# A change to a kernel

A Trainium2 kernel in Tile. Each change is traced through the code before it is run; then its result is given, and at the end why.

## The inputs

From the reference program:

~~~python
D_MODEL = 1024
BATCH = 1
SEQ = 256
DEPTH = 1
MEM_LEN = 256
D_MIX = D_MODEL
SSD_DIM = D_MIX // 2
SSD_HEAD_DIM = 64
SSD_HEADS = SSD_DIM // SSD_HEAD_DIM
SSD_GROUPS = 2
SSD_STATE = 64
CONV_K = 4
CHUNK = 128
SB_DIM = D_MIX - SSD_DIM
SB_HEAD_DIM = 64
SB_HEADS = SB_DIM // SB_HEAD_DIM
Q_BLOCK = 128
XA_HEADS = 4
XA_HEAD_DIM = 128
XA_DIM = XA_HEADS * XA_HEAD_DIM
D_FF = 4 * D_MODEL
EPS = 1e-5
GN = SSD_GROUPS * SSD_STATE
CONV_DIM = SSD_DIM + 2 * GN
IN_DIM = SSD_DIM + CONV_DIM + SSD_HEADS + 3 * SB_DIM
DEPTH_2 = 2
N_MIXERS = 2
N_CONV_LAYERS = (DEPTH_2 + N_MIXERS - 1) // N_MIXERS
N_NSA_LAYERS = DEPTH_2 // N_MIXERS
CONV_WIDTH = 31
N_HEADS = 16
HEAD_DIM = 64
N_KV = 4
GROUP = N_HEADS // N_KV
ROT_DIM = HEAD_DIM // 4
ROPE_THETA = 500000.0
CMP_LEN = 32
CMP_STRIDE = 16
CMP_HIDDEN = 256
SEL_LEN = 64
SEL_TOPK = 16
WINDOW = 512
D_FF_2 = 2816
FFN_CONV_WIDTH = 3
EPS_2 = 1e-6
PROJ_SIZES = (N_HEADS * HEAD_DIM,) + (N_KV * HEAD_DIM,) * 6 + (3 * N_HEADS,)
def setup_inputs(seed=0):
    out = dict(first_inputs(seed))
    for name, value in second_inputs(seed + 1).items():
        if name != "x":
            out[name + "_2"] = value
    return out
def setup_inputs(seed=0):
    import zlib
    import numpy as np
    out = dict(_drawn_inputs(seed))
    spreads = {}
    factors = {'conv_b': 3.416,
     'ssd_norm_g': 4.237,
     'sb_norm_g': 4.076,
     'norm_xa_g': 8.0,
     'norm_mem_g': 8.0,
     'norm_ff_g': 3.09,
     'conv_b_pw1_2': 3.88,
     'conv_ln_b_2': 4.075,
     'nsa_q_norm_2': 8.0,
     'nsa_kc_norm_2': 8.0,
     'nsa_ks_norm_2': 8.0,
     'nsa_kw_norm_2': 8.0,
     'nsa_pe_k_2': 8.0,
     'ffn_b_dw_2': 4.377}
    for name, (base, spread) in spreads.items():
        noise = np.random.default_rng([zlib.crc32(name.encode()), seed]).standard_normal(out[name].shape)
        drawn = base * np.exp(spread * noise) if base else spread * noise
        out[name] = __import__('jax').numpy.asarray(drawn.astype(out[name].dtype))
    for name, factor in factors.items():
        out[name] = (out[name] * factor).astype(out[name].dtype)
    return out
~~~

## The kernel

This version passes the check below. Parts that the changes do not touch are left out, as marked.

~~~python
import math
from contextlib import ExitStack
import numpy as np
import concourse.bass as bass
import concourse.tile as tile
from concourse import mybir
from concourse._compat import with_exitstack
F32 = mybir.dt.float32
F32R = mybir.dt.float32r
BF = mybir.dt.bfloat16
AF = mybir.ActivationFunctionType
ALU = mybir.AluOpType
AX = mybir.AxisListType
P = 128
T = 256
D = 1024
ND = 8
# ... lines 18 to 22 left out
NC4 = 8
NT2 = 8
NT1 = 4
FRONT_ORDER = "D0 X2 Z0 Q0 S0 X0 W0 Z1 W1 b0 L0 u2 u4 X1 u1 Q1 u0 Q2 L1 T0 E0 B0 G0 T1 u3 Y0 W4 G1 Y1 y0 b4 W2 W5 Q3 b1 W3 b2 V0 W6 y1 n0 W7 b3 b6 V1 b5 O1 b7 O3 O0 O2 a0 s0 N0 q0 w0 q1 o0 w1 w2 o1 w3 o2 o3"
NSA_ORDER = "W1 K1 W0 R1 G0 K0 H0 g0 p0 h0 R0 H1 n0 r0 C0 p1 n1 w0 h1 V0 w1 V1 c0 t0 r1 c1 p2 C1 u0 t1 n2 w2 r2 u1 c2 w3 o0 p3 t2 w4 o1 n3 u2 t3 r3 w5 o2 w6 o3 t4 c3 w7 t5 t6 o4 o5 u3 t7 o6 o7"
# ... lines 28 to 183 left out
def _offsets(items):
    o, out = 0, {}
    for name, n, *_ in items:
# ... lines 187 to 190 left out
_CONS = [("ident", P), ("ones", P), ("eps", 4), ("strict", P), ("tri", P), ("negtri", P), ("negone", P), ("blk", P), ("rot", P),
         ("cos", T), ("sin", T), ("cmpadd", 64), ("cmpmul", 64), ("pad", 2), ("sbmask", P), ("cmask", P)]
_COFF, _CN = _offsets(_CONS)
def _constants():
# ... lines 195 to 200 left out
    c["strict"] = i > j
    c["tri"] = i <= j
    c["negtri"] = -1.0 * (i >= j)
# ... lines 204 to 227 left out
    return np.concatenate([np.asarray(c[n], np.float32) for n, _ in _CONS], axis=1)
# ... lines 229 to 232 left out
def kernel_body(ctx: ExitStack, tc: tile.TileContext, x: bass.AP, mem: bass.AP, stream: bass.AP,
                           vecs: bass.AP, cons: bass.AP, out: bass.AP):
    nc = tc.nc
    cpool = ctx.enter_context(tc.tile_pool(name="cpool", bufs=1))
    wpool = ctx.enter_context(tc.tile_pool(name="wpool", bufs=1))
    apool = ctx.enter_context(tc.tile_pool(name="apool", bufs=1))
    spool = ctx.enter_context(tc.tile_pool(name="spool", bufs=2))
# ... lines 240 to 247 left out
    def mm(ps, l, r, start, stop, **kw):
        pe.matmul(ps, l, r, start=start, stop=stop, skip_group_check=True, **kw)
    masks = _COFF["sbmask"][0]
    ct = cpool.tile([P, masks], F32, name="ct")
    vt = cpool.tile([P, _VN], F32, name="vt")
    first = _COFF["strict"][0]
    idle = spool.tile([P, 2, T], BF, tag="t2", name="idle", bufs=NT2)
# ... lines 255 to 259 left out
    for key, width, _ in _PLAN:
# ... lines 261 to 265 left out
    def load_tokens(name, j):
        t = spool.tile([P, 2, T], F32, tag="t2", name="xin", bufs=NT2)
# ... lines 268 to 271 left out
    def con(name):
        o, n = _COFF[name]
        return ct[:, o:o + n]
# ... lines 275 to 277 left out
    ident, ones = con("ident"), con("ones")
    eps1, eps2, one, eps12 = (con("eps")[:, i:i + 1] for i in range(4))
# ... lines 280 to 284 left out
    def chunk(key, n):
# ... lines 286 to 288 left out
        act.activation(hi[:, :width], raw[:, :width], AF.Copy)
# ... lines 290 to 300 left out
    def up_pair(key, j, xs, mid=None):
        ps = up_bank([P, 2, T], "ps_" + key)
        if not any(x is xs for x in fed):
            fed.append(xs)
            ws = [chunk((key, 2 * j + i), P) for i in range(2)]
            for kt in range(0, ND, 2):
                for i in range(2):
                    for k in (kt, kt + 1):
                        mm_b(ps[:, i, :], ws[i], k, slice(None), xs, k, k == 0 and i == 0, k == ND - 1)
# ... lines 310 to 312 left out
        for i in range(2):
# ... lines 314 to 316 left out
            for kt in range(ND):
                mm_b(ps[:, i, :], w, kt, slice(None), xs, kt, kt == 0 and i == 0, kt == ND - 1)
        return ps
    def wide_pair(key, j, xs):
        ps = [bank([P, 2, T], "ps_" + key) for bank in (up_bank, ms_bank)]
# ... lines 322 to 338 left out
    def joined(dst, ps):
        act.activation(dst, ps[:, 1, :], AF.Copy)
# ... lines 341 to 356 left out
    class Acc:
# ... lines 358 to 360 left out
        def part(self, b, ws, xs, kx, last):
            for i in range(2):
                o = 2 * b + i
                for kt in range(2):
                    mm_b(self.b[b][:, i, :], ws[kt], 0, slice(P * o, P * o + P), xs, kx + kt,
# ... lines 366 to 375 left out
    def split(xs, sl, src):
        act.activation(xs.h[sl], src, AF.Copy)
        dve.tensor_sub(xs.l[sl], src, xs.h[sl].bitcast(F32))
    def pair_tile():
        t = apool.tile([P, ND, 2, T], F32R, tag="x", name="x", bufs=2)
# ... lines 381 to 383 left out
    def u_tile():
        t = apool.tile([P, 2, 2, T], F32R, tag="c4", name="us", bufs=NC4)
        return W(t[:, 0], t[:, 1])
    def rs_of(ss, n, eps, name, rows=P):
        r = spool.tile([P, T], F32, tag="rs", name=name, bufs=3)
# ... lines 389 to 391 left out
    def rt(r):
        return r.row() if isinstance(r, Norm) else r
    def rb(r, n=2):
        return rt(r)[:, None, :].to_broadcast([P, n, T])
    def square_sum(pairs, gain=None):
        sq = []
        for p, h2 in enumerate(pairs):
            sq.append(spool.tile([P, 2, T], F32, tag="t2", name="sq", bufs=NT2))
# ... lines 400 to 411 left out
    class Norm:
        def __init__(self, gain, eps, name="x", n=ND):
            self.xs = pair_tile()
            self.gain, self.eps, self.n, self.rs, self.pairs = gain, eps, n, None, []
        def feed(self, p, h2):
            for i in range(2):
                g = vec(self.gain, 2 * p + i)
                s = (slice(None), 2 * p + i)
                act.activation(self.xs.h[s], h2[:, i, :], AF.Copy, scale=g)
                dve.scalar_tensor_tensor(self.xs.l[s], h2[:, i, :], g, self.xs.h[s].bitcast(F32),
                                         op0=ALU.mult, op1=ALU.subtract)
            self.pairs.append(h2)
        def row(self):
            if self.rs is None:
# ... lines 426 to 428 left out
                self.rs = rs_of(ss, P * self.n, self.eps, "rs")
            return self.rs
    def tok_col(row):
        row = rt(row)
        ps = ms_bank([P, 2], "ps_col")
# ... lines 434 to 437 left out
        return c
    def v_cols(key, j, xs, col, v, ws=()):
        ps = up_bank([P, 2, 256], "ps_v")
        for hf in range(2):
            w = ws[hf] if hf < len(ws) else chunk((key, 2 * j + hf), 256)
            for t in range(2):
                for kt in range(4):
                    mm_a(ps[:, t, :], xs, 4 * hf + kt, slice(P * t, P * t + P), w, kt, slice(None),
                         hf == 0 and kt == 0 and t == 0, hf == 1 and kt == 3)
        if isinstance(col, Norm):
            col = tok_col(col)
        for t in range(2):
            act.activation(v[:, t, 256 * j:256 * j + 256], ps[:, t, :], AF.Copy, scale=col[:, t:t + 1])
        return col
    def new_h(name="hT"):
        return apool.tile([P, ND, T], F32, tag="hT", name=name)
    def dump(h):
        for t in range(2):
            for q in range(4):
                ps = ms_bank([P, 256], "ps_t")
                for i in range(2):
                    pe.transpose(ps[:, P * i:P * i + P], h[:, 2 * q + i, P * t:P * t + P], ident)
                ot = spool.tile([P, 256], F32, tag="t2", name="ot", bufs=NT2)
                act.activation(ot, ps, AF.Copy)
                nc.sync.dma_start(out[0, P * t:P * t + P, 256 * q:256 * q + 256], ot)
    mn = Norm("g_mem", eps1)
    wxv = [chunk(("xv", 0), 256)]
    nc.scalar.dma_start(ct[:, :first], cons[:, :first])
    mem_in += [load_tokens("memT", j) for j in range(1, 4)]
    wxv.append(chunk(("xv", 1), 256))
    for j in range(4):
        mn.feed(j, mem_in[j])
    ms_ = mn.xs
    kv = apool.tile([P, 2, 4, T], F32, tag="b8", name="kv")
    kxT = kv[:, 0]
    vx = kv[:, 1].rearrange("p (a b) t -> p a (b t)", a=2)
    col = v_cols("xv", 0, ms_, mn, vx, wxv)
    v_cols("xv", 1, ms_, col, vx)
    hT = new_h()
    for j in range(4):
        load(hT[:, 2 * j:2 * j + 2, :].rearrange("p a t -> p (a t)"), ("xT", j))
    nm = Norm("g_mix", eps1)
    for j in range(4):
        nm.feed(j, hT[:, 2 * j:2 * j + 2, :])
    xs, rs = nm.xs, nm
    for j in range(2):
        ps = up_pair("xk", j, ms_)
        dve.tensor_mul(kxT[:, 2 * j:2 * j + 2, :], ps, rb(mn))
        if j == 0:
            nc.sync.dma_start(vt[:, 16:], vecs[:, 16:])
        else:
            nc.sync.dma_start(ct[:, first:], cons[:, first:masks])
            mt = spool.tile([P, 2, P], F32, tag="t1", name="mt", bufs=NT1)
            nc.sync.dma_start(mt, cons[:, masks:].rearrange("p (a b) -> p a b", a=2))
    identb = cpool.tile([P, P], BF, name="identb")
    dve.tensor_copy(identb, ident)
    sbm = cpool.tile([P, 3, P], BF, name="sbm")
    pool.memset(sbm, 0.0)
    dve.tensor_copy(sbm[:, 0, :], mt[:, 0, :])
    dve.tensor_copy(sbm[:, 2, :], mt[:, 0, :])
    cmb = cpool.tile([P, 2, P], BF, name="cmb")
    dve.tensor_copy(cmb, mt[:, 1:2, :].to_broadcast([P, 2, P]))
    def squares_four(y):
        sq = [spool.tile([P, 2, T], F32, tag="t2", name="sq", bufs=NT2) for _ in range(2)]
        for p in range(2):
            act.activation(sq[p], y[:, 2 * p:2 * p + 2, :], AF.Square)
        return folded(*sq)
    def norm_four(y, sq, gain, eps, dst, k0):
        ss = ms_bank([P, T], "ss4")
        mm(ss, ones, sq, True, True)
        r = rs_of(ss, 512, eps, "rs4")
        for i in range(4):
            dve.scalar_tensor_tensor(y[:, i, :], y[:, i, :], vec(gain, i), r, op0=ALU.mult, op1=ALU.mult)
            split(dst, (slice(None), k0 + i), y[:, i, :])
    def four(name):
        return apool.tile([P, 4, T], F32, tag="c4", name=name, bufs=NC4)
    xc4 = four("xc4")
    xbc = spool.tile([P, 2, T], F32, tag="bcm", name="xbc", bufs=1)
    xc = [xc4[:, i, :] for i in range(4)] + [xbc[:, i, :] for i in range(2)]
    dt = spool.tile([P, 2, 8], F32, tag="dt", name="dt", bufs=1)
# ... lines 518 to 525 stand in the diff
        xp = spool.tile([P, 2, T + 3], F32, tag="xpad", name="xpad", bufs=2)
        pool.memset(xp[:, :, 0:3], 0.0)
        dve.tensor_mul(xp[:, :, 3:], ps, rb(rs))
        for i in range(2):
            f = 2 * j + i
            act.activation(xc[f], xp[:, i, 3:], AF.Identity, scale=vec("conv_w", 4 * f + 3), bias=vec("conv_b", f))
            for k in range(3):
                dve.scalar_tensor_tensor(xc[f], xp[:, i, k:k + T], vec("conv_w", 4 * f + k), xc[f],
                                         op0=ALU.mult, op1=ALU.add)
    def dt_raw(_):
        wdt = chunk(("dt", 0), 8)
        pdt = ms_bank([8, T], "pdt")
        for kt in range(ND):
            mm_b(pdt, wdt, kt, slice(0, 8), xs, kt, kt == 0, kt == ND - 1)
        st["dtr"] = dtr = spool.tile([8, T], F32, tag="t1", name="dtr", bufs=NT1)
        dve.tensor_mul(dtr, pdt, rt(rs)[0:8])
        dve.tensor_scalar(dtr, dtr, vec("dt_b")[0:8], None, op0=ALU.add)
    def dt_steps(_):
        pdt2 = ms_bank([P, 2, 8], "pdt2")
        for t in range(2):
            pe.transpose(pdt2[:, t, :], st["dtr"][:, P * t:P * t + P], ident[0:8, 0:8])
        act.activation(dta, pdt2, AF.Abs)
        fn(dta, dta, AF.Exp, scale=-1.0)
        fn(dta, dta, AF.Ln, bias=one)
# ... lines 550 to 555 stand in the diff
        ps = up_pair("z", j, xs)
        dve.tensor_mul(st["zs"][:, 2 * j:2 * j + 2, :], ps, rb(rs))
    def silu(i):
        c2 = xbc if i == 2 else xc4[:, 2 * i:2 * i + 2, :] if i < 2 else st["zs"][:, 2 * i - 6:2 * i - 4, :]
        fn(c2, c2, AF.Silu)
    def xdt_of(c):
        if "xdt" not in st:
            st["xdt"] = apool.tile([P, 2, 8, 64], F32, tag="c4", name="xdt", bufs=NC4)
        ps = acc_bank([P, 8, 64], "xt")
        for f in range(4):
# ... lines 566 to 577 stand in the diff
        pe.transpose(pb, xc[4][:, 0:P], ident)
        bm = spool.tile([P, P], F32, tag="t1", name="bm", bufs=NT1)
        act.activation(bm, pb, AF.Copy)
        xds = spool.tile([P, 8, 64], F32, tag="t2", name="xds", bufs=NT2)
        dve.tensor_mul(xds, st["xdt"][:, 0], st["dec", 0][:, :, P - 1:P].to_broadcast([P, 8, 64]))
# ... lines 583 to 590 stand in the diff
            dve.tensor_copy(ab_[:, :, g, :], dta[:, 1, 4 * g:4 * g + 4, None].to_broadcast([P, 4, 64]))
        pe_ = acc_bank([P, 4, P], "eac")
        for j in range(4):
            mm(pe_[:, j, :], ab_[:, j].rearrange("p a b -> p (a b)"), con("tri"), j == 0, True)
        st["cme"] = cme = spool.tile([P, 4, P], F32, tag="t2", name="cme", bufs=NT2)
        fn(cme, pe_, AF.Exp)
        dve.tensor_mul(cme, cme, xc[5][:, None, P:T].to_broadcast([P, 4, P]))
    def grams(c):
        cb = spool.tile([P, 2, P], F32, tag="t1", name="cb", bufs=NT1)
        d = st["dec", c]
        for g in range(2):
            r = slice(64 * g, 64 * g + 64)
            pc = ms_bank([P, P], "pc")
            mm(pc, xc[4][r, P * c:P * c + P], xc[5][r, P * c:P * c + P], True, True)
            dve.tensor_mul(cb[:, g, :], pc, con("tri"))
        for g in range(2):
            dve.tensor_mul(d[:, 4 * g:4 * g + 4, :], d[:, 4 * g:4 * g + 4, :], cb[:, g:g + 1, :].to_broadcast([P, 4, P]))
    def scan(c):
        if not c:
            st["py"] = [acc_bank([P, 2, T], "py%d" % i) for i in range(2)]
        for hd in range(8):
            f, u = divmod(hd, 2)
            g = hd // 4
# ... lines 614 to 621 stand in the diff
        dve.tensor_mul(xc4[:, 2 * p:2 * p + 2, :], xc4[:, 2 * p:2 * p + 2, :], st["zs"][:, 2 * p:2 * p + 2, :])
        if p:
            st["sq"] = squares_four(xc4)
    def ssd_norm(_):
        norm_four(xc4, st["sq"], "g_ssd", eps1, ya, 0)
    def residual(acc, h, nm=None, bias=None):
        hn = h
        for p in range(4):
            s = slice(2 * p, 2 * p + 2)
            if bias is None:
                dve.tensor_add(hn[:, s, :], acc.b[p], h[:, s, :])
            else:
                for i in range(2):
                    dve.scalar_tensor_tensor(hn[:, 2 * p + i, :], acc.b[p][:, i, :], vec(bias, 2 * p + i),
                                             h[:, 2 * p + i, :], op0=ALU.add, op1=ALU.add)
            if nm is not None:
                nm.feed(p, hn[:, s, :])
        return hn
    def sb_value(j):
        if "v" not in st:
            st["v"] = apool.tile([P, 2, 512], F32, tag="c4", name="v1", bufs=NC4)
# ... lines 643 to 659 stand in the diff
        fn(ab, ab, AF.Exp, scale=-1.0)
        fn(ab, ab, AF.Ln, bias=one)
        sp = spool.tile([P, 3, P], F32, tag="sb_p", name="sb_p")
        dve.scalar_tensor_tensor(sp, ps, 0.0, ab, op0=ALU.max, op1=ALU.add)
        parts = W(*[spool.tile([P, 3, P], F32R, tag="t2", name="sb_" + p, bufs=NT2) for p in "hl"])
        split(parts, slice(None), sp)
        st["zt", hd] = ps, sp, parts
    def sb_breaks(hd):
        ps, sp, parts = st["zt", hd]
        mm(ps, negtri, parts.h, False, False)
        mm(ps, negtri, parts.l, False, False)
        mm(ps[:, 1, :], con("negone"), sp[:, 2, :], False, True)
        st["w", hd] = w = spool.tile([P, 3, P], F32, tag="t2", name="sb_w", bufs=NT2)
        fn(w, ps, AF.Exp)
    def sb_out(i):
        po = ms_bank([P, T], "po")
        for u in range(2):
            r = slice(64 * u, 64 * u + 64)
            c = slice(128 * i + 64 * u, 128 * i + 64 * u + 64)
            w = st["w", 2 * i + u]
            mm(po[r, :], st["v"][:, 0, c], w[:, 0:2, :], True, False)
            mm(po[r, P:T], st["v"][:, 1, c], w[:, 2, :], False, True)
        act.activation(st["oT"][:, i, :], po, AF.Copy)
    def wo_first(_):
        st["acc"] = Acc("wo")
        st["acc"].add(("wo", 0), ya, 0)
    def sb_squares(_):
        st["sq"] = squares_four(st["oT"])
    def mixed(_):
        norm_four(st["oT"], st["sq"], "g_sb", eps1, ya, 4)
        st["acc"].add(("wo", 2), ya, 2)
        st["acc"].last(("wo", 4), ya, 4, ya, 6)
        st["nm"] = Norm("g_xa", eps1)
        residual(st["acc"], hT, st["nm"])
    sc = 1.0 / math.sqrt(128.0)
    def xa_query(j):
        if not j:
            st["qx"], st["ox"] = four("qx"), pair_tile()
        ps = up_pair("xq", j, st["nm"].xs)
        dve.tensor_mul(st["qx"][:, 2 * j:2 * j + 2, :], ps, rb(st["nm"]))
    def xa_weights(hd):
        ps = acc_bank([P, 2, T], "xl")
        for t in range(2):
            mm(ps[:, t, :], st["qx"][:, hd, P * t:P * t + P], kxT[:, hd, :], t == 0, True)
        nmx = spool.tile([P, 2], F32, tag="nmx", name="nmx")
        dve.tensor_reduce(nmx, ps, axis=AX.X, op=ALU.max)
        dve.tensor_scalar(nmx, nmx, -sc, None, op0=ALU.mult)
        e = spool.tile([P, 2, T], F32, tag="t2", name="xe", bufs=NT2)
        sm = spool.tile([P, 2], F32, tag="xsm", name="xsm")
        for t in range(2):
            fn(e[:, t, :], ps[:, t, :], AF.Exp, bias=nmx[:, t:t + 1], scale=sc, accum_out=sm[:, t:t + 1])
        dve.reciprocal(sm, sm)
        for t in range(2):
            dve.tensor_scalar(e[:, t, :], e[:, t, :], sm[:, t:t + 1], None, op0=ALU.mult)
        st["e", hd] = e
    def xa_out(hd):
        e, ox = st["e", hd], st["ox"]
        pt = up_bank([P, 2, T], "xpt")
        for m in range(2):
            for t in range(2):
                pe.transpose(pt[:, m, P * t:P * t + P], e[:, t, P * m:P * m + P], ident)
        et = spool.tile([P, 2, T], F32, tag="t2", name="xet", bufs=NT2)
        act.activation(et, pt, AF.Copy)
        po = ms_bank([P, T], "xpo")
        for m in range(2):
            mm(po, vx[:, m, P * hd:P * hd + P], et[:, m, :], m == 0, m == 1)
        s = (slice(None), hd)
        act.activation(ox.h[s], po, AF.Copy)
        dve.tensor_sub(ox.l[s], po, ox.h[s].bitcast(F32))
    steps = {"X": xbc_pair, "D": dt_raw, "S": dt_steps, "Z": gate, "u": silu, "T": xdt_of, "L": decay, "B": state,
             "E": reads, "G": grams, "Y": scan, "y": gated, "n": ssd_norm, "V": sb_value, "Q": sb_query,
             "W": sb_weights, "b": sb_breaks, "O": sb_out, "s": sb_squares, "a": wo_first, "N": mixed,
             "q": xa_query, "w": xa_weights, "o": xa_out}
    for step in FRONT_ORDER.split():
        steps[step[0]](int(step[1]))
    ox = st["ox"]
    acc = Acc("xo")
    acc.last(("xo", 0), ox, 0, ox, 2)
    nm = Norm("g_ff", eps1)
    hT = residual(acc, hT, nm)
    xs, rs = nm.xs, nm
    acc = Acc("ff2")
    pend = None
    for j in range(NF1 // 2 + 1):
        if j < NF1 // 2:
            ps = wide_pair("ff1", j, xs)
            rt(rs)
            r = spool.tile([P, 2, T], F32, tag="t2", name="fr", bufs=NT2)
            for i in range(2):
                joined(r[:, i, :], ps[i])
            dve.scalar_tensor_tensor(r, r, 0.0, rb(rs), op0=ALU.max, op1=ALU.mult)
            u = spool.tile([P, 2, T], F32, tag="t2", name="fu", bufs=NT2)
            act.activation(u, r, AF.Square)
            us = u_tile()
            split(us, slice(None), u)
# ... lines 755 to 759 left out
    gg = cpool.tile([P, 8], F32, name="gg")
    ones_e = spool.tile([P, P], F32, tag="t1", name="ones_e", bufs=NT1)
    dve.tensor_scalar(ones_e, ones, EPS2, None, op0=ALU.mult)
    dve.tensor_mul(gg, vec("g_fin", 0, 8), vec("g_m0", 0, 8))
    class Norm2(Norm):
        def __init__(self):
            self.xs, self.rs, self.pairs = pair_tile(), None, []
        def feed(self, p, h2):
            for i in range(2):
                f = 2 * p + i
                act.activation(self.xs.h[:, f, :], h2[:, i, :], AF.Copy, scale=gg[:, f:f + 1])
                dve.scalar_tensor_tensor(self.xs.l[:, f, :], h2[:, i, :], gg[:, f:f + 1], self.xs.h[:, f, :].bitcast(F32),
                                         op0=ALU.mult, op1=ALU.subtract)
            self.pairs.append(h2)
        def row(self):
            if self.rs is None:
# ... lines 776 to 780 left out
                self.rs = rs_of(ssb, D, eps12, "rsb")
                self.ra = rs_of(ssa, D, eps1, "ra1")
            return self.rs
        def h(self):
            for f in range(ND):
                dve.scalar_tensor_tensor(hT[:, f, :], hT[:, f, :], vec("g_fin", f), self.ra, op0=ALU.mult, op1=ALU.mult)
    nm2 = nm = Norm2()
    hT = residual(acc, hT, nm)
    xs, rs = nm.xs, nm
    cv = {}
    def dft_load():
        raw, _ = raw_chunk(("dft", 0))
# ... lines 793 to 797 left out
        act.activation(hi[:, :512], raw[:, :512], AF.Copy)
# ... lines 799 to 801 left out
        cv["g"] = spool.tile([P, 2, P], F32, tag="rs", name="ginv", bufs=3)
        act.activation(cv["g"], raw[:, 512:768].rearrange("p (m n) -> p m n", m=2), AF.Copy)
        cv["v"] = apool.tile([P, 2, D], F32, tag="b8", name="spec")
        cv["raw"], cv["taps"] = raw, taps
    def tap_spectra(m, b):
        s = slice(512 * b, 512 * b + 512)
        ps = up_bank([P, 512], "ps_sp")
        mm(ps, cv["raw"][0:32, 768 + P * m:768 + P * m + P], cv["taps"][0:32, s], True, True)
        act.activation(cv["v"][:, m, s], ps, AF.Copy)
    def project(key):
        kind, b = key
        cv[key] = ps = [acc_bank([P, 512], "ps_pw%d" % t) for t in range(2)]
        cv["b", key] = bb = spool.tile([P, 512], F32, tag="bb", name="bb", bufs=2)
        off = offs["b_pw1", 0][0] + 512 * b + D * (kind == "g")
        row = stream[off:off + 512]
        nc.sync.dma_start(bb, bass.AP(row.tensor, row.offset, [[0, P], [1, 512]]))
        for k in range(4):
# ... lines 819 to 821 left out
            for t in range(2):
                for kt in range(2):
                    mm_a(ps[t], xs, 2 * k + kt, slice(P * t, P * t + P), w, kt, slice(None),
# ... lines 825 to 829 left out
    def biased(key, t):
        y = spool.tile([P, 512], F32, tag="t2", name="pw", bufs=NT2)
        dve.scalar_tensor_tensor(y, cv[key][t], cv["col"][:, t:t + 1], cv["b", key], op0=ALU.mult, op1=ALU.add)
# ... lines 833 to 837 left out
    def glu(b):
        if not b:
            ut = apool.tile([P, 2, 2, D], F32R, tag="x", name="ut", bufs=2)
            cv["u"] = W(ut[:, 0], ut[:, 1])
        for t in range(2):
            y = biased(("a", b), t)
            dve.tensor_mul(y, y, cv["s", b][t])
            split(cv["u"], (slice(None), t, slice(512 * b, 512 * b + 512)), y)
    def forward(b, t, banks):
        s = slice(512 * b, 512 * b + 512)
        u = cv["u"]
        for m in range(2):
# ... lines 850 to 855 left out
            q = apool.tile([P, 512], F32, tag="c4", name="sq", bufs=NC4)
            dve.scalar_tensor_tensor(q, ps, con("pad")[:, m:m + 1], cv["v"][:, m, s], op0=ALU.add, op1=ALU.mult)
# ... lines 858 to 863 left out
            cv["st", t] = spool.tile([P, 2, 6], F32, tag="bst", name="bst")
        dve.bn_stats(cv["st", t][:, b, :], ps)
    def normed(t):
# ... lines 867 to 871 left out
        dve.scalar_tensor_tensor(r[:, 1:2], mv[:, 0:1], -1.0, r[:, 0:1], op0=ALU.mult, op1=ALU.mult)
        for b in range(2):
            y = spool.tile([P, 512], F32, tag="t2", name="yn", bufs=NT2)
            if b == 1 - t:
                dve.tensor_scalar(y, cv["y", b, t], mv[:, 0:1], r[:, 0:1], op0=ALU.subtract, op1=ALU.mult)
# ... lines 877 to 885 left out
    def activated(p):
        y = spool.tile([P, 2, T], F32, tag="t2", name="ya", bufs=NT2)
        for i in range(2):
            f = 2 * p + i
            fn(y[:, i, :], cv["t", p][:, i, :], AF.Silu, scale=vec("ln_g", f), bias=vec("ln_b", f))
            split(ys, (slice(None), f), y[:, i, :])
# ... lines 892 to 925 left out
    xs, rs = nm.xs, nm
    def ffn_up(lay, j, xs, rs, us):
        wd, bd = "w_dw%d" % lay, "b_dw%d" % lay
        ps = wide_pair("up%d" % lay, j, xs)
        a = spool.tile([P, 2 + T], F32, tag="t1", name="fa", bufs=NT1)
        pool.memset(a[:, 0:2], 0.0)
        joined(a[:, 2:], ps[0])
        dve.tensor_mul(a[:, 2:], a[:, 2:], rt(rs))
        vv = spool.tile([P, T], F32, tag="t1", name="fv", bufs=NT1)
        joined(vv, ps[1])
        dve.tensor_mul(vv, vv, rt(rs))
        c = spool.tile([P, T], F32, tag="t1", name="fc", bufs=NT1)
        act.activation(c, a[:, 2:], AF.Identity, scale=vec(wd, 3 * j + 2), bias=vec(bd, j))
        for k in range(2):
            dve.scalar_tensor_tensor(c, a[:, k:k + T], vec(wd, 3 * j + k), c, op0=ALU.mult, op1=ALU.add)
        fn(c, c, AF.Silu)
        dve.tensor_mul(c, c, vv)
        split(us, (slice(None), j % 2), c)
    def conv_ffn(lay, xs, rs, add, last):
        n, u = NF2 // 2, {}
        for j in range(n + 1):
            if j < n:
                u[j] = u_tile()
                for i in range(2):
                    ffn_up(lay, 2 * j + i, xs, rs, u[j])
# ... lines 951 to 955 left out
    conv_ffn(0, xs, rs, lambda j, u: acc.add(("dn0", 2 * j), u, 0),
# ... lines 957 to 959 left out
    xs, rs = nm.xs, nm
    kh = apool.tile([P, 4, 2, T], F32R, tag="b8", name="kh")
    kl = [apool.tile([P, 2, 2, T], F32R, tag="c4", name="kl%d" % u, bufs=NC4) for u in range(2)]
    halves = (slice(0, 64), slice(64, 128))
    for u in range(2):
        pool.memset(kl[u][halves[1 - u]].bitcast(F32), 0.0)
    def head_norm(src, gain, y, n=2 * T):
        sq = spool.tile([P, 2, T], F32, tag="t2", name="hsq", bufs=NT2).rearrange("p a t -> p (a t)")[:, :n]
        act.activation(sq, src, AF.Square)
        ps = ms_bank([P, 2 * T], "hms")[:, :n]
        mm(ps, con("blk"), sq, True, True)
        fn(sq, ps, AF.Ln, bias=eps2)
        fn(sq, sq, AF.Exp, scale=-0.5)
        dve.scalar_tensor_tensor(y, src, vec(gain) if isinstance(gain, str) else gain, sq, op0=ALU.mult, op1=ALU.mult)
        return y
    def rope(y):
        pr = ms_bank([P, 2, T], "rot")
        mm(pr, con("rot"), y, True, True)
        t1 = spool.tile([P, 2, T], F32, tag="t2", name="rt", bufs=NT2)
        dve.tensor_mul(t1, pr, rb(con("sin")))
        t2 = spool.tile([P, 2, T], F32, tag="t2", name="rt2", bufs=NT2)
        dve.tensor_mul(t2, y, rb(con("cos")))
        dve.tensor_add(t1, t1, t2)
        return t1
    def windows(key, pen):
        ps = up_pair(key, 0, xs)
        kc = spool.tile([P, 2, T], F32, tag="t2", name="kc", bufs=NT2)
        dve.tensor_mul(kc, ps, rb(rs))
        x2 = apool.tile([P, 4, T], F32, tag="c4", name="x2", bufs=NC4)
        pool.dma_start(x2[0:64, 1:4:2, :], kc[64:128])
        pool.dma_start(x2[64:128, 0:3:2, 0:T - 1], kc[0:64, :, 1:])
        act.activation(x2[0:64, 0:3:2, :], kc[0:64], AF.Copy)
        act.activation(x2[64:128, 1:4:2, 0:T - 1], kc[64:128, :, 1:], AF.Copy)
        zf = apool.tile([P, 16, 4, 15], F32, tag="c4", name="zf", bufs=NC4)
        xw = x2.rearrange("p g (n m w) -> p m g n w", m=8, w=2)[..., 0]
        for half in range(2):
            dve.tensor_add(zf[:, 8 * half:8 * half + 8], xw[:, :, :, half:half + 15],
                           vec(pen, 8 * half, 8)[:, :, None, None].to_broadcast([P, 8, 4, 15]))
        return zf.rearrange("p m g n -> p m (g n)")
    def hidden(wk, z):
        ps = acc_bank([P, 256], "pz")
# ... lines 1001 to 1005 left out
    def gated(ps):
        hs, hc = [spool.tile([60, 256], F32, tag="t1", name="hc", bufs=NT1) for _ in range(2)]
        act.activation(hs, ps[64:124], AF.Copy)
# ... lines 1009 to 1019 left out
    vn = apool.tile([P, 2, 2, T], F32, tag="c4", name="vn", bufs=NC4)
    def keys(a):
        kk, gain = (("nks", "g_ks"), ("nkw", "g_kw"))[a]
        ps = up_pair(kk, 0, xs)
        kr = spool.tile([P, 2, T], F32, tag="t2", name="kr", bufs=NT2)
        dve.tensor_mul(kr, ps, rb(rs))
# ... lines 1026 to 1028 left out
    def values(a):
        v_cols(("nvs", "nvw")[a], 0, xs, rs, vn[:, a])
    def key_parts(a):
        k = rope(st["y", a])
        for u, r in enumerate(halves):
            act.activation(kh[r, u:4:2, a, :], k[r], AF.Copy)
# ... lines 1035 to 1045 left out
    def n_gates():
        wg = chunk(("ng", 0), 48)
        pg = ms_bank([48, T], "pg")
        for kt in range(ND):
            mm_b(pg, wg, kt, slice(0, 48), xs, kt, kt == 0, kt == ND - 1)
        gt = spool.tile([48, T], F32, tag="t1", name="gt", bufs=NT1)
        dve.tensor_mul(gt, pg, rt(rs)[0:48])
# ... lines 1053 to 1063 left out
    dve.tensor_scalar(gq, vec("g_q"), -0.125, None, op0=ALU.mult)
    cadd = con("cmpadd").rearrange("p (t n) -> p t n", t=2)
    cmul = con("cmpmul").rearrange("p (t n) -> p t n", t=2)
    qn8 = {}
    qq = {}
    def n_project(j):
        ps = up_pair("nq", j, xs)
        qn8[j] = spool.tile([P, 2, T], F32, tag="t2", name="qraw", bufs=NT2)
        dve.tensor_mul(qn8[j], ps, rb(rs))
# ... lines 1073 to 1075 left out
    def n_rope(j):
        qq[j] = apool.tile([P, 2, 2, T], F32R, tag="c4", name="qq", bufs=NC4)
        q = rope(qn8[j])
        for u, r in enumerate(halves):
            act.activation(qq[j][r, :, u, :], q[r], AF.Copy)
# ... lines 1081 to 1084 left out
    def n_weights(i):
        gp, qp, gsel = i // 4, qq[i // 2][:, i % 2], g_of(i)
        es = []
        for t in range(2):
# ... lines 1089 to 1091 left out
            if t == 0:
                e = spool.tile([P, 2, 2, n], F32, tag="t2", name="ne0", bufs=NT2)
            else:
                e = apool.tile([P, 2, 2, n], F32, tag="c4", name="ne1", bufs=NC4)
# ... lines 1096 to 1111 left out
            for u in range(2):
                for a in range(2):
                    pool.tensor_scalar(e[:, u, a, :], e[:, u, a, :], sm2[:, u, a:a + 1], 0.0, op0=ALU.mult, op1=ALU.add)
            es.append(e)
        return es
    def n_cmp(j):
# ... lines 1118 to 1123 left out
        ec = spool.tile([P, 2, 4, 32], F32, tag="t1", name="ec", bufs=NT1)
        dve.tensor_sub(ec, cadd[:, :, None, :].to_broadcast([P, 2, 4, 32]), pc)
# ... lines 1126 to 1128 left out
        dve.tensor_sub(ecv, ecv, mx[:, :, None].to_broadcast([P, 8, 32]))
        fn(ec, ec, AF.Exp)
        dve.tensor_mul(ec, ec, cmul[:, :, None, :].to_broadcast([P, 2, 4, 32]))
# ... lines 1132 to 1138 left out
        dve.tensor_mul(ecv, ecv, sm[:, :, None].to_broadcast([P, 8, 32]))
        return ec
    def n_turn(es):
        pts = []
        for t in range(2):
            for kt in range(t + 1):
# ... lines 1145 to 1148 left out
                s = spool.tile([P, 4, P], F32, tag="t2", name="nps", bufs=NT2)
                act.activation(s, pt, AF.Copy)
                pts.append((t, kt, s))
        return pts
    def n_turn_cmp(ec):
# ... lines 1154 to 1156 left out
        ect = spool.tile([P, T], F32, tag="t1", name="ect", bufs=NT1)
        dve.tensor_copy(ect, pct)
        return ect
    def n_out(i, pts, ect):
# ... lines 1161 to 1169 left out
        sl = (slice(None), i)
        act.activation(ot.h[sl], po, AF.Copy)
        dve.tensor_sub(ot.l[sl], po, ot.h[sl].bitcast(F32))
    def cmp_keys(hk):
# ... lines 1174 to 1178 left out
        act.activation(kcr, pk, AF.Copy)
        y = head_norm(kcr, "g_kc", kcr, 60)
        for g in range(4):
            r = slice(64 * (g % 2), 64 * (g % 2) + 64)
# ... lines 1183 to 1195 left out
    st = {}
# ... lines 1197 to 1221 left out
    xs, rs = nm.xs, nm
    htok = apool.tile([P, 2, D], F32, tag="b8", name="htok")
    for t in range(2):
        for q in range(2):
# ... lines 1226 to 1228 left out
            act.activation(htok[:, t, 512 * q:512 * q + 512], ps.rearrange("p a b -> p (a b)"), AF.Copy)
    ob = [acc_bank([P, 512], "ob%d" % i) for i in range(4)]
    def add(j, u):
        ws = [chunk(("dn1", 2 * j + kt), D) for kt in range(2)]
        last = j == NF2 // 2 - 1
        for t in range(2):
            for q in range(2):
                for kt in range(2):
                    mm_a(ob[2 * t + q], u, kt, slice(P * t, P * t + P), ws[kt], 0, slice(512 * q, 512 * q + 512),
                         j == 0 and kt == 0, last and kt == 1)
                if last:
                    o_ = htok[:, t, 512 * q:512 * q + 512]
                    dve.tensor_add(o_, ob[2 * t + q], o_)
                    nc.sync.dma_start(out[0, P * t:P * t + P, 512 * q:512 * q + 512], o_)
    conv_ffn(1, xs, rs, add, lambda j, a, b: (add(j, a), add(j + 1, b)))
_OUTS = [((1, 256, 1024), "float32")]
def _layout(I):
    I = {n: np.asarray(a) for n, a in I.items()}
    total = sum(P * w for _, w, _ in _PLAN)
    stream = np.empty(total, np.float32)
    o = 0
    for _, width, f in _PLAN:
        stream[o:o + P * width].reshape(P, width)[...] = f(I)
        o += P * width
    vecs = np.concatenate([np.asarray(f(I)).reshape(P, n) for _, n, f in _VECS], axis=1)
# ... lines 1254 to 1273 left out
~~~

## The check

Each version is built for the chip and then run in the instruction-level simulator with its race detector on. The run must end, and the outputs must be finite and agree with the reference within bounds. A version can fail by a data race, a semaphore race, a deadlock, NaN or inf, wrong values, a read of memory that it has not written, or a refusal by the build. The simulator fills memory that was never written with NaN and refuses most reads of bytes that still belong to an earlier tile. Tile gives a tile its slot at its first write; tiles of one tag take their slots in the order in which the code first writes them, while other ready work may be reordered; a deadlock over slots is found when the kernel is built.

## Change 1, to the kernel above

~~~diff
--- before.py
+++ after.py
@@ -518,8 +518,11 @@
     dta = spool.tile([P, 2, 8], F32, tag="dta", name="dta", bufs=1)
     an = spool.tile([P, 8], F32, tag="an", name="an", bufs=1)
     ya = pair_tile()
-    negtri = cpool.tile([P, P], F32R, name="negtri")
+    early = spool.tile([P, 512], F32R, tag="bb", name="early", bufs=2)
+    negtri, strict = early[:, 0:P], early[:, P:2 * P]
     pool.tensor_copy(negtri, con("negtri"))
+    pool.tensor_copy(strict, con("strict"))
+    dtp = [early[:, 2 * P + 16 * i:2 * P + 16 * i + 16].rearrange("p (t h) -> p t h", t=2) for i in range(2)]
     st = {}
     def xbc_pair(j):
         ps = up_pair("xbc", j, xs)
@@ -550,6 +553,8 @@
         dve.scalar_tensor_tensor(dt, pdt2, 0.0, dta, op0=ALU.max, op1=ALU.add)
         fn(an, vec("a_log", 0, 8), AF.Exp)
         dve.scalar_tensor_tensor(dta, dt, -1.0, an[:, None, :].to_broadcast([P, 2, 8]), op0=ALU.mult, op1=ALU.mult)
+        dve.tensor_copy(dtp[0], dta)
+        dve.tensor_sub(dtp[1], dta, dtp[0].bitcast(F32))
     def gate(j):
         if not j:
             st["zs"] = four("zs")
@@ -566,12 +571,14 @@
             pe.transpose(ps[:, 2 * f:2 * f + 2, :].rearrange("p a b -> p (a b)"), xc[f][:, P * c:P * c + P], ident)
         dve.tensor_mul(st["xdt"][:, c], ps, dt[:, c, :, None].to_broadcast([P, 8, 64]))
     def decay(c):
-        ra = apool.tile([P, 8, P], F32, tag="c4", name="ra", bufs=NC4)
-        dve.tensor_mul(ra, con("tri")[:, None, :].to_broadcast([P, 8, P]), dta[:, c, :, None].to_broadcast([P, 8, P]))
+        ra = [apool.tile([P, 8, P], F32R, tag="c4", name="ra", bufs=NC4) for _ in range(2)]
+        for r_, a in zip(ra, dtp):
+            dve.tensor_mul(r_, con("tri")[:, None, :].to_broadcast([P, 8, P]), a[:, c, :, None].bitcast(F32).to_broadcast([P, 8, P]))
         st["dec", c] = d = apool.tile([P, 8, P], F32, tag="c4", name="dec", bufs=NC4)
         for g in range(2):
             ps = acc_bank([P, 4, P], "seg")
-            mm(ps, con("strict"), ra[:, 4 * g:4 * g + 4, :], True, True)
+            for i in range(2):
+                mm(ps, strict, ra[i][:, 4 * g:4 * g + 4, :], i == 0, i == 1)
             fn(d[:, 4 * g:4 * g + 4, :], ps, AF.Exp)
     def state(_):
         pb = ms_bank([P, P], "pb")
@@ -583,8 +590,11 @@
         pst = ms_bank([P, 4, 64], "pst")
         for g in range(2):
             mm(pst[64 * g:64 * g + 64], bm[:, 64 * g:64 * g + 64], xds[:, 4 * g:4 * g + 4, :], True, True)
-        st["prev"] = prev = spool.tile([P, 4, 64], F32, tag="t1", name="prev", bufs=NT1)
-        act.activation(prev, pst, AF.Copy)
+        st["prev"] = prev = spool.tile([P, 2, 4, 64], F32, tag="t2", name="prev", bufs=NT2)
+        pool.memset(prev, 0.0)
+        for g in range(2):
+            r = slice(64 * g, 64 * g + 64)
+            act.activation(prev[r, g], pst[r], AF.Copy)
     def reads(_):
         ab_ = spool.tile([P, 4, 2, 64], F32, tag="t2", name="abc", bufs=NT2)
         for g in range(2):
@@ -614,8 +624,7 @@
             o_ = st["py"][f // 2][64 * u:64 * u + 64, f % 2, P * c:P * c + P]
             mm(o_, st["xdt"][:, c, hd, :], st["dec", c][:, hd, :], c == 0 and f % 2 == 0, c == 0)
             if c:
-                r = slice(64 * g, 64 * g + 64)
-                mm(o_, st["prev"][r, hd % 4, :], st["cme"][r, hd % 4, :], False, True)
+                mm(o_, st["prev"][:, g, hd % 4, :], st["cme"][:, hd % 4, :], False, True)
     def gated(p):
         for f in (2 * p, 2 * p + 1):
             dve.scalar_tensor_tensor(xc[f], xc[f], vec("d_skip", f), st["py"][p][:, f % 2, :], op0=ALU.mult, op1=ALU.add)
@@ -643,17 +652,20 @@
         st["col"] = v_cols("v", j, xs, st.get("col", rs), st["v"])
     def sb_query(i):
         if "qT" not in st:
-            st["qT"], st["kT"], st["oT"] = four("qT"), four("kT"), four("oT")
+            st["kT"], st["oT"] = four("kT"), four("oT")
+        st["qT", i] = q = spool.tile([P, 2, T], F32, tag="t2", name="qT", bufs=NT2)
         ps = up_pair("qk", i, xs)
-        dve.scalar_tensor_tensor(st["qT"][:, i, :], ps[:, 0, :], 0.125, rt(rs), op0=ALU.mult, op1=ALU.mult)
+        for u in range(2):
+            r = slice(64 * u, 64 * u + 64)
+            pool.memset(q[slice(64 - 64 * u, 128 - 64 * u), u, :], 0.0)
+            dve.scalar_tensor_tensor(q[r, u, :], ps[r, 0, :], 0.125, rt(rs)[r], op0=ALU.mult, op1=ALU.mult)
         dve.tensor_mul(st["kT"][:, i, :], ps[:, 1, :], rt(rs))
     def sb_weights(hd):
         i, u = divmod(hd, 2)
-        r = slice(64 * u, 64 * u + 64)
-        qT, kT = st["qT"], st["kT"]
+        qT, kT = st["qT", i], st["kT"]
         ps = acc_bank([P, 3, P], "zt")
-        mm(ps[:, 0:2, :], kT[r, i, 0:P], qT[r, i, :], True, False)
-        mm(ps[:, 2, :], kT[r, i, P:T], qT[r, i, P:T], False, False)
+        mm(ps[:, 0:2, :], kT[:, i, 0:P], qT[:, u, :], True, False)
+        mm(ps[:, 2, :], kT[:, i, P:T], qT[:, u, P:T], False, False)
         mm(ps, identb, sbm, False, False)
         ab = spool.tile([P, 3, P], F32, tag="sb_a", name="sb_a")
         act.activation(ab, ps, AF.Abs)
~~~

### Trace

1. Hunks in order.
 - H1: `negtri` leaves `cpool`. `early` [P,512] F32R takes tag `bb` (2 slots, 2 KiB) and holds `negtri`, `strict` and `dtp[0..1]`.
 - H2: `dt_steps` writes `dtp` as high and low parts of `dta`.
 - H3: `decay` makes two F32R `ra` tiles (tag `c4`, 8 slots) and two matmuls per `seg` bank.
 - H4: `prev` becomes [P,2,4,64] in `t2`, zeroed by Pool and then half filled per g.
 - H5: `scan` reads all 128 partitions of `prev` and `cme`.
 - H6: `sb_query` drops the shared `qT`, adds a `t2` tile `st["qT", i]` per call, and keeps `kT` and `oT` under the old test. `sb_weights` contracts over 128 partitions.

2. H1, space and bytes. `early` is 512 × 4 = 2048 B, the same as `bb` in `project`, so the tag does not grow, and `cpool` loses 512 B. Columns used are 0–127, 128–255, 256–271 and 272–287; 288–511 are never read. Do the later `bb` tiles meet a held slot? The last reader of `early` is `sb_breaks`, in the front steps, and `project` comes after them. No collision.

3. H2. `dve.tensor_copy(dtp[0], dta)` follows the write of `dta`, and `dtp[1]` subtracts the rounded part, the same scheme as `split`. Both parts exist at S0; the first `decay` is L0, later in `FRONT_ORDER`. The operands are SBUF on VectorE.

4. H3. Does the mask lose bits in F32R? `tri` holds 0 and 1, so each product is a part already rounded, or 0. `strict` is also 0/1. The pair `i == 0, i == 1` starts once and adds once per `seg` tile, 4 × 128 = 512 fp32 columns, one bank. The Trainium skill's PSUM page gives 512 fp32 as one matmul's limit, and this meets it exactly.

5. H4 and H5. `prev` is 2 × 4 × 64 × 4 = 2048 B, the size of a `t2` slot. The memset covers both g planes, then `prev[r, g]` takes `pst[r]` for 64 partitions. In `scan`, for hd = 0 (g = 0), rows 64–127 of `prev[:, 0]` are 0, so they add 0 × `cme`. `cme` is fully written by `fn(cme, pe_, AF.Exp)` and the multiply with `xc[5]`, all 128 rows. For hd = 7, g = 1 and hd % 4 = 3, rows 0–63 are 0. The sums equal the old ones.

6. H6, the new query tile. u = 0: memset of partitions 64–127 in plane 0, data in 0–63. u = 1: memset of 0–63 in plane 1, data in 64–127. All of `q` is written. A 128-row contraction then adds zeros from the other head, provided `kT[:, i]` is finite in all rows; `dve.tensor_mul(st["kT"][:, i, :], ...)` fills all 128.

7. H6, `t2` slots (8). Around W4 in code order these are live: parts of head 1 (2), `w0`, `qT` 1, `qT` 2, `cme`, `prev` = 7; the two parts of head 4 make 9. Does that stall for good? `cme` and `prev` end at Y1, which needs G1 (tag `t1`) and banks already held, not the blocked tile, so Y1 may go ahead. At W5, parts of head 1 end with b1's matmuls, which need no new `t2` slot. The kernel before the change also needed b1's matmuls ahead there, since `sb_p` has 2 slots and sp1, sp2 were held when sp5 came. No cycle shows.

8. H6, the guard. The kept line is `if "qT" not in st:`. Who sets the key `"qT"`? Before, `st["qT"], st["kT"], st["oT"] = ...` did. Now the only stores are `st["kT"], st["oT"] = four("kT"), four("oT")` and `st["qT", i] = q`, whose key is the tuple `("qT", i)`. The string `"qT"` is never a key, and no other printed front step stores it. So the test is true on each of the four calls, and each call replaces `st["kT"]` and `st["oT"]`.

9. Run by hand over `FRONT_ORDER`.
 - Q0: kT#0, row [:, 0] written. W0 and W1 (i = 0) read kT#0[:, 0]: correct.
 - Q1: kT#1, [:, 1] written; no step reads it.
 - Q2: kT#2, [:, 2] written only.
 - W4 (hd 4, i = 2): reads kT#2[:, 2], written.
 - W2 (hd 2, i = 1): `mm(ps[:, 0:2, :], kT[:, i, 0:P], ...)` reads kT#2[:, 1], bytes 1024–2047 of the slot. Nothing ever writes them under this tile.
 - W5 (i = 2): good.
 - Q3: kT#3, [:, 3] written.
 - W3 (hd 3, i = 1): reads kT#3[:, 1], also never written.
 - W6 and W7 (i = 3): good.

10. What do those bytes hold? kT#2 takes its `c4` slot at the write of [:, 2]. The bytes are either never written, hence NaN, or were last written by an earlier tile such as kT#1 or an `ra`, hence stale bytes that still belong to that tile. The simulator refuses the second; the first is a read of memory never written. Either way the read at W2 is invalid on every schedule, because no instruction could be ordered before it to fill row 1.

11. Does something fail earlier? `oT` is first written at O1, after Q3, so only oT#3 takes a slot and it is used consistently. In `c4` at T0: `zs`, `xc4`, dec0, kT#2, two `ra`, dec1, `xdt` = 8, within 8 even if L1's `ra` pair were still held. kT#1 has no reader and frees after its write. So the extra `kT` tiles do not make a slot cycle.

12. Weighing. The split matmuls, the padded `prev` and the padded queries hold up, and the slot pressure resolves. The dead guard is certain: W2 multiplies a key row that its tile never received. The forecast is a failure as a read of memory unwritten or still another tile's; NaN showing first is the less likely face of the same fault.

Verdict before the run: it reads memory that it has not written, or goes out of bounds (chance of passing: 3 in 100).

### Result

The version read memory that it had not written, or went out of bounds.

~~~text
RuntimeError: Attempt to read data for sbuf tensor kT_1023 (id: 129) accessed memory that's uninitialized
~~~

## Trying a fix

Step 8 found this fault: the guard tests the key "qT", which is never stored. The message's kT tile (suffix 1023, id 129) is one of the repeated allocations; step 9's W2 read of its row 1 fits. The guard must test "kT", a key that Q0 stores.

~~~diff
--- before.py
+++ after.py
@@ -652,5 +652,5 @@
         st["col"] = v_cols("v", j, xs, st.get("col", rs), st["v"])
     def sb_query(i):
-        if "qT" not in st:
+        if "kT" not in st:
             st["kT"], st["oT"] = four("kT"), four("oT")
         st["qT", i] = q = spool.tile([P, 2, T], F32, tag="t2", name="qT", bufs=NT2)
~~~

Only Q0 now allocates kT and oT, so Q0 to Q3 fill the four rows of one kT before each head reads its row. That kT stays in c4 until W7; with the two ra tiles the tag reaches about 8 of 8 slots at T0, no more than when qT shared it. The t2 pressure is unchanged and the failing version already built. The remaining risk is a value or numeric fault that the stopped run hid. Chance of passing: 90 in 100.

The patched version passed the check.

The run confirms that one `kT` holding all four rows ends the uninitialized read; the patched version was not run on a chip. This cures the fault, adds no wait beyond real use of the tile, and gives up no part of the change. The guards on `"v"` and `"xdt"` already test keys that they store, so the printed code shows no other place to mend. No hunk was run alone.

## Why change 1 failed

A create-once guard that tests for a missing key must test one that the first call stores; the code alone decides this. Before the change one statement stored `qT`, `kT` and `oT` together, so testing any one of the three protected them all. On a chip (not run) head 2 would multiply whatever bytes the third tile's slot held, which nothing makes its keys, so the result could be harmed too.

The trace in hindsight. Step 8 decided it, by asking who still stores the key `"qT"`, and step 9 followed the four calls to W2; both hold. The message does not say which of the four `kT` tiles was read; W2 is likely the reader, being the first bad one in code order. Recounted: at W4 seven `t2` tiles plus two parts make 9 against 8 slots; `c4` at T0 holds 8; row 1 of `kT` is bytes 1024 to 2047. Step 7 ended in "No cycle shows" by reasoning about ready work. The failing version reached the simulator, and the patched version ran to its end, which settles that doubt. The split `seg` matmuls, the zero-padded `prev` and the padded queries passed together in the patched version.

To carry over. When a change turns a shared dictionary entry into per-call entries, search for every membership test on the old key: a create-once guard that tests for a missing key must test one that the first call still stores, or later calls replace the tiles that earlier calls filled.
